# A change to a kernel

A Trainium2 kernel in raw Bass. Each change is traced through the code before it is run; then its result is given, and at the end why.

## The inputs

From the reference program:

~~~python
D_MODEL = 1024
BATCH = 1
SEQ = 512
DEPTH = 1
CTX_LEN = 256
GRID_W = 64
EPS = 1e-6
N_ATTN_HEADS = 8
ATTN_DH = 64
ATTN_DV = 2 * ATTN_DH
ATTN_QK_DIM = N_ATTN_HEADS * 2 * ATTN_DH
ATTN_V_DIM = N_ATTN_HEADS * ATTN_DV
ATTN_SCALE = ATTN_DH ** -0.5
ATTN_QBLOCK = 128
ROPE_THETA = 10000.0
ROPE_AXIS_DIM = ATTN_DH // 2
D_SSD = D_MODEL
SSD_HEADDIM = 64
SSD_HEADS = D_SSD // SSD_HEADDIM
SSD_GROUPS = 4
SSD_HPG = SSD_HEADS // SSD_GROUPS
SSD_STATE = 128
SSD_CONV_W = 3
SSD_CHUNK = 64
XBC_DIM = D_SSD + 2 * SSD_GROUPS * SSD_STATE
IN_SPLITS = (ATTN_QK_DIM, 2 * ATTN_QK_DIM, 2 * ATTN_QK_DIM + ATTN_V_DIM, 2 * ATTN_QK_DIM + ATTN_V_DIM + D_SSD, 2 * ATTN_QK_DIM + ATTN_V_DIM + D_SSD + XBC_DIM, 2 * ATTN_QK_DIM + ATTN_V_DIM + D_SSD + XBC_DIM + 2 * SSD_HEADS)
IN_COLS = IN_SPLITS[-1] + 2 * D_MODEL
N_EXPERTS = 64
EXPERT_FF = 256
SHARED_FF = 256
TOP_K = 8
N_EXPERT_GROUPS = 8
TOPK_GROUPS = 4
ROUTED_SCALE = 2.5
MOE_BLOCK = 128
DEPTH_2 = 2
HEAD_DIM = 64
def setup_inputs(seed=0):
    out = dict(first_inputs(seed))
    for name, value in second_inputs(seed + 1).items():
        if name != "x":
            out[name + "_2"] = value
    return out
def setup_inputs(seed=0):
    import zlib
    import numpy as np
    out = dict(_drawn_inputs(seed))
    spreads = {}
    factors = {'lam_k2': 2.92, 'd_skip': 2.817, 'conv_b_2': 4.95}
    for name, (base, spread) in spreads.items():
        noise = np.random.default_rng([zlib.crc32(name.encode()), seed]).standard_normal(out[name].shape)
        drawn = base * np.exp(spread * noise) if base else spread * noise
        out[name] = jnp.asarray(drawn.astype(out[name].dtype))
    for name, factor in factors.items():
        out[name] = (out[name] * factor).astype(out[name].dtype)
    return out
~~~

## The kernel

This version passes the check below. Parts that the changes do not touch are left out, as marked.

~~~python
import itertools
import numpy as np
import concourse.bass as bass
from concourse import mybir
from contextlib import ExitStack
F32 = mybir.dt.float32
ACT = mybir.ActivationFunctionType
ALU = mybir.AluOpType
AX = mybir.AxisListType.X
P = 128
D = 1024
KD = D // P
SEQ = 512
NT = SEQ // P
CTX = 256
# ... lines 16 to 23 left out
        self.sem, self.n = sem, 0
# ... lines 25 to 41 left out
        self.ps = ctx.enter_context(nc.psum_tensor("banks", [P, 8, GW], F32))
# ... lines 43 to 73 left out
    def sem(self, name):
        self.uid += 1
        s = self.nc.alloc_semaphore(f"{name}_{self.uid}")
        self.sems.append(s)
        return s
# ... lines 79 to 93 left out
        for at, k, w, src in parts:
# ... lines 95 to 114 left out
class SplitRing:
# ... lines 116 to 141 left out
    def ahead(self, sp, tiles, pairs=()):
        first = len(self.sizes)
        for i, pair in enumerate(pairs):
# ... lines 145 to 148 left out
        tiles, self.early = tiles[self.early:], 0
# ... lines 150 to 191 left out
    def low(self, c, dve):
# ... lines 193 to 199 left out
        high, low = self.pair(n)
        c.nc.vector.tensor_tensor(low[:, 0:z], self.raw[n % RAW_SLOTS][:, 0:z], high[:, 0:z].bitcast(F32), ALU.subtract).then_inc(self.low_ready, 1)
# ... lines 202 to 210 left out
def split_stage(c, pairs):
    nc = c.nc
    with ExitStack() as s:
# ... lines 214 to 220 left out
        def _(dve):
            for n, (high, low, values) in enumerate(pairs):
                dve.wait_ge(rounded, n + 1)
                nc.vector.tensor_tensor(low, values, high.bitcast(F32), ALU.subtract)
# ... lines 225 to 236 left out
class Begun:
    def __init__(self, h, pairs):
        self.h, self.pairs, self.slots = h, pairs, []
    def half(self, c, pe, i, z):
        if z == 0 and i % 2 == 0:
            self.slots.append(c.split.take(pe))
        slot, tok = self.slots[i // 2], slice(z * FT, (z + 1) * FT)
        for k in range(KD):
            at = (2 * k + i % 2) * P
            last = mm3(c, c.ps[:, i, tok], [x[:, at:at + P] for x in slot], [x[:, k, tok] for x in self.h], k == 0, k == KD - 1)
# ... lines 247 to 253 left out
        at = (2 * k + v) * P
        return mm3(c, c.ps[:, v], [x[:, at:at + P] for x in self.slot], [x[:, k] for x in self.h], k == 0, k == KD - 1)
def turned_block(c, t, k, order):
    blk = c.ps[:, 2 * (t % 2) + k // 4, (k % 4) * P:(k % 4 + 1) * P]
    return order(blk) if order else blk
# ... lines 259 to 301 left out
KA = A_W // P
B_HEADS = 16
DH = 64
FF = 2816
KF = FF // P
FT = 256
def dilated_attention(c, triples, pair, tiles):
    nc = c.nc
    J = len(triples)
    with ExitStack() as s:
# ... lines 312 to 316 left out
        total = c.sb(s, "sums", [P, 3])
        share = c.sb(s, "shares", [P, 3])
        scored = c.sem("jt_scored")
# ... lines 320 to 330 left out
        def scores(i):
            return c.ps[:, 2 * (i % 2):2 * (i % 2) + 2].rearrange("p b n -> p (b n)")[:, 0:A_W]
# ... lines 333 to 342 left out
        def _(pe):
            for i in range(J + 3):
                if i < J:
                    if i >= 2:
                        pe.wait_ge(masked, i - 1)
                    for at, w, q, k in triples[i]["scores"]:
                        last = nc.tensor.matmul(scores(i)[:, at:at + w], q, k, start=True, stop=True)
                    last.then_inc(scored, 1)
                if 0 <= i - 3 < J:
# ... lines 352 to 356 left out
                    for g, (p0, values) in enumerate(triples[j]["values"]):
                        for x, (b, v) in enumerate(values):
# ... lines 359 to 390 left out
        def _(dve):
            for i in range(J + 4):
                if i < J:
                    z = slice(i % 3, i % 3 + 1)
                    dve.wait_ge(scored, i + 1)
# ... lines 396 to 398 left out
                    nc.vector.tensor_tensor_reduce(pr[:, i % 3], scores(i), triples[i]["mask"], 1.0, 4 * NEG, ALU.add, ALU.max, top[:, z]).then_inc(masked, 1)
                    dve.wait_ge(masked, i + 1)
                    nc.vector.tensor_scalar(nm[:, z], top[:, z], -DH ** -0.5, None, ALU.mult).then_inc(biased, 1)
                if 0 <= i - 1 < J:
                    j = i - 1
                    z = slice(j % 3, j % 3 + 1)
# ... lines 405 to 410 left out
                if 0 <= i - 4 < J and (i - 4) % 2:
                    n = (i - 4) // 2
                    dve.wait_ge(highs, n + 1)
                    nc.vector.tensor_tensor(dst(1, n), drained(n), dst(0, n).bitcast(F32), ALU.subtract).then_inc(lows, 1)
                if i == J // 2:
                    c.split.low_ahead(c, dve)
def project_heads(c, jobs, src, ahead=None, given=None, spare=(), scratch=None, pool_work=None, beside=None, tables=None, late=None, first=None, begun=None, opened=None):
    nc = c.nc
    ready = len(begun.pairs) if begun else 0
    works = [(n, w) for n, (_, ws) in enumerate(jobs) for w in ws]
    ropes = [w for _, w in works if w["rope"]]
    place = [sum(bool(v["rope"]) == bool(w["rope"]) for _, v in works[:i]) for i, (_, w) in enumerate(works)]
    first_of = [sum(len(v) for _, v in jobs[:n]) for n in range(len(jobs))]
    with ExitStack() as s:
        parts = given or (c.sb(s, "src_high", [P, KD, SEQ], F32R), c.sb(s, "src_low", [P, KD, SEQ], F32R))
        pieces = range(0) if given else range(2)
# ... lines 427 to 456 left out
        def _(pe):
# ... lines 458 to 468 left out
            if pieces:
                pe.wait_ge(src_low, 2)
            for n, (_, ws) in enumerate(jobs):
# ... lines 472 to 498 left out
        def _(act):
            for x in pieces:
# ... lines 501 to 503 left out
            for i, (job, w) in enumerate(works):
# ... lines 505 to 521 left out
        def _(dve):
            for x in pieces:
                dve.wait_ge(src_high, x + 1)
                nc.vector.tensor_tensor(parts[1][:, 4 * x:4 * x + 4], src[:, 4 * x:4 * x + 4], parts[0][:, 4 * x:4 * x + 4].bitcast(F32), ALU.subtract).then_inc(src_low, 1)
            c.split.low(c, dve)
            r = -1
            for i, (job, w) in enumerate(works):
# ... lines 529 to 546 left out
class Rows:
# ... lines 548 to 554 left out
    def root(self, c, pool, t):
        at = slice(t, t + 1)
# ... lines 557 to 560 left out
class Turn:
    def __init__(self, c, row, xg, rs, rooted, banks, high, low):
        self.row, self.xg, self.rs, self.rooted, self.banks, self.high, self.low = row, xg, rs, rooted, banks, high, low
# ... lines 564 to 585 left out
    def low_out(self, c, dve, t):
        for h in range(2):
            dve.wait_ge(self.highs, 2 * t + h + 1)
            c.nc.vector.tensor_tensor(self.low(t, h), self.half(c, t, h), self.high(t, h).bitcast(F32), ALU.subtract).then_inc(self.lows, 1)
class Residual:
# ... lines 591 to 607 left out
    def root(self, c, pool, t):
        at = slice(t, t + 1)
# ... lines 610 to 787 left out
def final_product(c, pe, res, place, n):
    weights = []
    def product(t, hf):
        tok = slice(t * P, (t + 1) * P)
        if t == 0:
            weights.append(group_weights(c, pe, n, hf == 0))
        high, low = weights[hf]
        for j in range(n):
            last = mm3(c, c.ps[:, 2 * t + hf], (place[0][:, j, tok], place[1][:, j, tok]), (high[:, j], low[:, j]),
# ... lines 797 to 804 left out
def project_norm(c, w, groups, lhs, gain, scratch, rows_of, ahead, begun, rows_late=None):
    nc = c.nc
    with ExitStack() as s:
# ... lines 808 to 818 left out
        def _(pe):
            for i, (g, n) in enumerate(groups[:-1]):
                for hf in range(2):
                    high, low = group_weights(c, pe, n)
                    for t in range(NT):
                        tok = slice(t * P, (t + 1) * P)
                        for j in range(n):
                            mm3(c, c.ps[:, 2 * t + hf], (lhs[0][:, g + j, tok], lhs[1][:, g + j, tok]), (high[:, j], low[:, j]),
# ... lines 827 to 847 left out
def ffn(c, l, big, src, gain, next_rows, ahead, early, store, opened, following):
    nc, t = c.nc, c.t
    w_up, w_down = t["w_up_2"][l], t["w_down_2"][l]
    with ExitStack() as s:
# ... lines 852 to 857 left out
        columns = c.sb(s, "tap_columns", [P, 4, 2 * KF])
# ... lines 859 to 898 left out
        def _(pe):
# ... lines 900 to 911 left out
            for i, (first, n) in enumerate(DOWN[:-1]):
                high_part, low_part = parts_of(i)
                pe.wait_ge(lhs_low, i + 1)
                for hf in range(2):
                    high, low = group_weights(c, pe, n)
                    for tile in (2, 3, 0, 1):
                        if i == 0 and hf == 0:
                            pe.wait_ge(convd, 2 * (KF - 1, KF, KF - 2, KF - 2)[tile])
                        tok = slice(tile * P, (tile + 1) * P)
                        for j in range(n):
                            last = mm3(c, c.ps[:, 2 * tile + hf], (high_part[:, j, tok], low_part[:, j, tok]), (high[:, j], low[:, j]),
# ... lines 923 to 981 left out
        def _(dve):
            def lhs_part(i):
# ... lines 984 to 986 left out
                nc.vector.tensor_tensor(low, gT[:, first:first + n], high.bitcast(F32), ALU.subtract).then_inc(lhs_low, 1)
# ... lines 988 to 1044 left out
class ForgetBeside:
    def __init__(self, c, s, fx, t, lf):
# ... lines 1047 to 1051 left out
        self.ready, self.summed, self.parted = c.sem("forget_ready"), c.sem("forget_summed"), c.sem("forget_parted")
# ... lines 1053 to 1073 left out
    def act(self, act, i):
# ... lines 1075 to 1080 left out
        if i == 6:
            act.wait_ge(self.summed, 1)
            c.nc.scalar.activation(fx.chigh[:], c.ps[0:3 * B_HEADS, 4], ACT.Copy).then_inc(self.parted, 1)
    def dve(self, dve, i, left):
# ... lines 1085 to 1092 left out
        if i == 4:
            dve.wait_ge(self.ready, 3)
            for n in (0, 2):
                c.nc.vector.scalar_tensor_tensor(lf[:, :, n * B_HEADS:(n + 1) * B_HEADS], fx.z, 0.0, fx.e, ALU.min, ALU.subtract).then_inc(self.ready, 1)
# ... lines 1097 to 1099 left out
        if i == 8:
            dve.wait_ge(self.parted, 1)
            c.nc.vector.tensor_copy(fx.cT[0:B_HEADS], fx.chigh[0:B_HEADS].bitcast(F32))
            r = slice(2 * B_HEADS, 3 * B_HEADS)
            c.nc.vector.tensor_tensor(fx.cT[r], c.ps[r, 4], fx.chigh[r].bitcast(F32), ALU.subtract)
class FoxRoom:
    PB = 5
    def __init__(self, c, big, rows, qT, kT, vp):
        self.qT, self.kT, self.vp = qT, kT, vp
        W = KD * SEQ
        self.pT = big[:, 0:W].rearrange("p (k n) -> p k n", k=KD)
        self.qp = [c.over(big, "q_parts_even", [P, 2, 2, SEQ], F32R, 2 * W), c.over(big, "q_parts_odd", [P, 2, 2, SEQ], F32R, W)]
# ... lines 1112 to 1123 left out
        at = c.split.highs % 2
# ... lines 1125 to 1127 left out
    def clear(self, c, pool, p):
        c.nc.gpsimd.memset(self.qp[p][:].bitcast(F32), 0.0).then_inc(self.cleared, 1)
    def prepare(self, c, pool, f):
        qp, kp, done = self.qp[f % 2], self.kp[f % 2], self.prepared
        first, second = slice(0, DH), slice(DH, P)
# ... lines 1133 to 1135 left out
        c.nc.gpsimd.tensor_copy(qp[first, 0, 0], self.qT[first, f]).then_inc(done, 1)
        pool.wait_ge(done, 6 * f + 2)
        c.nc.gpsimd.tensor_copy(qp[second, 1, 0], self.qT[second, f]).then_inc(done, 1)
        pool.wait_ge(done, 6 * f + 3)
        c.nc.gpsimd.tensor_tensor(kp[:, 1], self.kT[:, f], kp[:, 0].bitcast(F32), ALU.subtract).then_inc(done, 1)
        c.nc.gpsimd.tensor_tensor(qp[first, 0, 1], self.qT[first, f], qp[first, 0, 0].bitcast(F32), ALU.subtract).then_inc(done, 1)
        pool.wait_ge(done, 6 * f + 5)
        c.nc.gpsimd.tensor_tensor(qp[second, 1, 1], self.qT[second, f], qp[second, 1, 0].bitcast(F32), ALU.subtract).then_inc(done, 1)
# ... lines 1144 to 1152 left out
def fox(c, t, room):
    nc = c.nc
    U = B_HEADS * NT
    PB = room.PB
    room.more(c)
    pT, qp, kp, pr, vp = room.pT, room.qp, room.kp, room.pr, room.vp
    oT = [c.rounded(room.kT), c.rounded(room.qT)]
    with ExitStack() as s:
        nm = c.sb(s, "minus_max", [P, 4])
        l = c.sb(s, "sums", [P, PB])
        scored = c.sem("fox_scored")
# ... lines 1164 to 1172 left out
        def scores(n):
            return c.ps[:, n % 4, 0:(n % NT + 1) * P]
# ... lines 1175 to 1178 left out
        def _(pool):
# ... lines 1180 to 1182 left out
            for f in range(2, KD):
                pool.wait_ge(scored, 8 * (f - 1))
                room.prepare(c, pool, f)
        @block.tensor
        def _(pe):
            for n in range(U + 5):
                if n < U:
# ... lines 1190 to 1196 left out
                    q = [qp[f % 2][:, half, x, i * P:W] for x in range(2)]
                    k = [kp[f % 2][:, x, 0:W] for x in range(2)]
                    nc.tensor.matmul(scores(n), q[0], k[0], start=True, stop=False)
                    nc.tensor.matmul(scores(n), q[0], k[1], start=False, stop=False)
                    nc.tensor.matmul(scores(n), q[1], k[0], start=False, stop=False)
                    nc.tensor.matmul(scores(n), room.pick_r[:, h], room.cT[:, 0:W], start=False, stop=False)
                    nc.tensor.matmul(c.ps[:, n % 4, i * P:W], room.ident_r[:], room.causal_r[:], start=False, stop=True).then_inc(scored, 1)
# ... lines 1204 to 1223 left out
        def _(act):
            for n in range(U + 6):
                if n < U:
# ... lines 1227 to 1230 left out
                    nc.scalar.activation(pr[n % PB][:, 0:W], scores(n), ACT.Exp, bias=nm[:, n % 4:n % 4 + 1],
# ... lines 1232 to 1248 left out
        def _(dve):
            for n in range(U + 7):
                if n < U:
                    dve.wait_ge(scored, n + 1)
                    if n >= 4:
                        dve.wait_ge(expd, n - 3)
                    nc.vector.tensor_reduce(nm[:, n % 4:n % 4 + 1], scores(n), AX, ALU.max, negate=True).then_inc(maxed, 1)
# ... lines 1256 to 1263 left out
                if j >= 0 and j % 8 == 7:
                    f = j // 8
                    dve.wait_ge(highed, f + 1)
                    nc.vector.tensor_tensor(oT[1][:, f], c.ps[:, 6 + f % 2], oT[0][:, f].bitcast(F32), ALU.subtract).then_inc(left, 1)
# ... lines 1268 to 1270 left out
def block2(c, out, y_dram, acc):
# ... lines 1272 to 1275 left out
    def four(k0, tile):
        return slice(k0, k0 + 4), slice(tile * P, (tile + 1) * P)
    def own_banks(tile, h):
        return 2 * tile + h
    with ExitStack() as s2:
# ... lines 1281 to 1305 left out
        with ExitStack() as s:
# ... lines 1307 to 1311 left out
            with ExitStack() as sa:
                qT = c.sb(sa, "qT", [P, KA, SEQ])
# ... lines 1314 to 1329 left out
                for dst, off in ((qT, 0), (kT, A_W)):
# ... lines 1331 to 1342 left out
                for cc in range(4):
                    own = slice(cc * P, (cc + 1) * P)
                    for hd in range(4):
                        p0 = DH * (hd % 2)
                        wide, near, far = [(qT[p0:p0 + DH, x // 2, own], kT[p0:p0 + DH, x // 2]) for x in (hd, hd + 4, hd + 8)]
                        value = lambda x, b: v[:, b, x * DH:(x + 1) * DH]
                        triples.append(dict(
                            scores=[(0, SEQ, wide[0], wide[1]), (SEQ, P, near[0], near[1][:, own]), (SEQ + P, P, far[0], far[1][:, own])],
# ... lines 1351 to 1353 left out
            place = [c.sb(s, f"{name}_{i}", [P, n]) for i, (name, n) in enumerate(
# ... lines 1355 to 1362 left out
        with ExitStack() as s:
# ... lines 1364 to 1374 left out
            with ExitStack() as sa:
                qT = c.sb(sa, "qT", [P, KD, SEQ])
                kT = c.sb(sa, "kT", [P, KD, SEQ])
                lf = c.sb(sa, "log_forget", [P, NT, 3 * B_HEADS])
                kv = [c.over(big, f"kv_{x}", [P, KD, SEQ], F32R, i * KD * SEQ) for i, x in enumerate(("high", "low"))]
# ... lines 1380 to 1393 left out
                q_jobs = features(t["w_q_b_2"][0], 0, qT, DH ** -0.5)
                k_jobs = features(kvf, 0, kT, 1.0)
                room = FoxRoom(c, big, rows, qT, kT, vp)
# ... lines 1397 to 1426 left out
def constants():
# ... lines 1428 to 1432 left out
    tok = np.concatenate([np.arange(SEQ)[r::4] for r in range(4)])
    rel = tok[:, None] - tok[None, :]
# ... lines 1435 to 1445 left out
    ang = tok.astype(np.float32)[None, :] * inv[:, None]
# ... lines 1447 to 1458 left out
    row = (np.arange(SEQ) // 64).astype(np.float32)
# ... lines 1460 to 1475 left out
class EarlyExperts:
# ... lines 1477 to 1482 left out
    def load(self, c, sp):
        t = c.t
        sp.dma_start(self.router, cols(t["w_router"][0], 0, EXPERTS)).then_inc(self.router_in, 16)
        for v, name in enumerate(("w_sh_gate", "w_sh_up")):
# ... lines 1487 to 1493 left out
        low = c.sb(s1, "h_low", [P, KD, SEQ])
# ... lines 1495 to 1516 left out
def front(c, h, hc, low, lowc, lam, cond, subln, ssd_gain, yT, xt, btok, bT, cT, taps, bias, loads, conv_first):
    nc, t = c.nc, c.t
    flat = lambda a: a[:].rearrange("p a b -> p (a b)")
    with ExitStack() as s:
# ... lines 1521 to 1527 left out
        columns = spare[:, 0:COLUMNS]
# ... lines 1529 to 1658 left out
        def _(pool):
            for n, (a, z) in enumerate(((0, 2), (2, NT), (NT, TC))):
# ... lines 1661 to 1666 left out
        def _(dve):
# ... lines 1668 to 1694 left out
            def parts(k):
# ... lines 1696 to 1702 left out
                nc.vector.tensor_tensor(h[1][:, k], tmp[:, k % 2], h[0][:, k].bitcast(F32), ALU.subtract).then_inc(lows, 1)
                dve.wait_ge(tmps, 2 * k + 2)
                dve.wait_ge(highs, 2 * k + 2)
                nc.vector.tensor_tensor(hc[1][:, k], tmpc[:, k % 2], hc[0][:, k].bitcast(F32), ALU.subtract).then_inc(lows, 1)
# ... lines 1707 to 1752 left out
            L(nc.vector.tensor_tensor(lam[:], le[:, 1:2], le[:, 0:1], ALU.subtract))
            nc.vector.tensor_scalar(lam[:], lam[:], -LAM_INIT, None, ALU.add)
def ssd(c, s0, w_in, h, hc, xt, yT, first):
# ... lines 1756 to 1768 left out
    with ExitStack() as s:
        btok = c.sb(s, "B_tokens", [P, TC, SSD_G * P])
        with ExitStack() as b:
# ... lines 1772 to 1785 left out
            with ExitStack() as bb:
# ... lines 1787 to 1799 left out
                def _(pe):
# ... lines 1801 to 1811 left out
                    for half in range(2):
                        out = c.ps[:, 1 + half, 0:18 * SSD_H].rearrange("p (t n) -> p t n", t=3)
                        for n, (m, c0, w) in enumerate(((LE, 0, 16), (GT, 0, 16), (GE, 16, 16), (LT, 16, 16), (ONES, 0, 32))):
# ... lines 1815 to 1819 left out
                def _(act):
                    c.split.high(c, act)
                    nc.scalar.activation(arow[:], arow[:], ACT.Exp).then_inc(step, 1)
                    for n, (bank, a, z) in enumerate(((3, 0, CTX), (4, CTX, CTX + SEQ))):
# ... lines 1824 to 1864 left out
        with ExitStack() as b:
# ... lines 1866 to 1887 left out
            def _(act):
                act.wait_ge(wt_ready, 2)
                for i in range(1, len(plan), 2):
# ... lines 1891 to 1893 left out
                    for hd in range(SSD_H):
                        at = slice(hd * SSD_P, (hd + 1) * SSD_P)
# ... lines 1896 to 1913 left out
            def _(pe):
                for i, (d, ch, _, _) in enumerate(plan):
# ... lines 1916 to 1926 left out
            def _(dve):
# ... lines 1928 to 1930 left out
                for i, (d, ch, to, frm) in enumerate(plan):
# ... lines 1932 to 1945 left out
    with ExitStack() as s:
# ... lines 1947 to 1968 left out
        U = len(units)
# ... lines 1970 to 1973 left out
        def _(pool):
            def root(j):
                at = slice(j, j + 1)
# ... lines 1977 to 1990 left out
        def _(pe):
            for i in range(U + 1):
                if i < U:
# ... lines 1994 to 1999 left out
                    tok = slice(tile * P, (tile + 1) * P)
                    nc.tensor.matmul(c.ps[:, b, 0:P], bT[:, g, CTX + tile * P:CTX + (tile + 1) * P], cT[:, g, tok], start=True, stop=True)
                    nc.tensor.matmul(c.ps[:, b + 1], tri[:, GT], spin[:, i % 3, 0], start=True, stop=True)
                    nc.tensor.matmul(c.ps[:, b + 2], tri[:, LT], spin[:, i % 3, 1], start=True, stop=True)
                    for d in range(2):
                        last = nc.tensor.matmul(c.ps[:, b + 3, d * GP:(d + 1) * GP], cT[:, g, tok], hs[d][:, tile, g * GP:(g + 1) * GP],
                                                start=True, stop=True)
                    last.then_inc(done, 1)
                if i:
# ... lines 2009 to 2011 left out
                    for hd in range(HG):
                        at = slice(hd * SSD_P, (hd + 1) * SSD_P)
# ... lines 2014 to 2017 left out
                if i < U:
# ... lines 2019 to 2021 left out
                    for k in range(KD):
                        last = mm3(c, c.ps[:, 4 * (i % 2) + 1, 0:GP], [a[:, k, tok] for a in h], [a[:, k] for a in w], k == 0, k == KD - 1)
# ... lines 2024 to 2098 left out
def conv_project(c, w_in, h, hc, xt, bT, cT, btok, taps, bias, scratch):
    nc = c.nc
    N = 16
    ALL = CTX + SEQ
    parts = lambda i: ((0, CTX), (CTX, ALL)) if i < 12 else ((CTX, ALL),)
    with ExitStack() as s:
        c.split.buffers(c, s)
        ua, xf = (scratch[:, i * 2 * ALL:(i + 1) * 2 * ALL].rearrange("p (i n) -> p i n", n=ALL) for i in range(2))
# ... lines 2107 to 2132 left out
                            last = mm3(c, bank(i, a), [part[:, k] for part in w], [part[:, k] for part in (hc if a == 0 else h)], k == 0, k == KD - 1)
                    last.then_inc(done, 1)
                if i and i - 1 < 12:
                    j = i - 1
                    pe.wait_ge(silud, j + 1)
                    if j >= 2:
                        pe.wait_ge(taken_v, j - 1)
                        pe.wait_ge(taken_a, j - 1)
                    for tile in range(TC):
                        last = nc.tensor.transpose(c.ps[:, 4 + 2 * (j % 2) + tile // 4, (tile % 4) * P:(tile % 4 + 1) * P],
                                                   feature(j)[:, tile * P:(tile + 1) * P], c.ident[:])
                    last.then_inc(turned, 1)
            warm(c, 2, 14)
        def tokens(j, a, z):
            return xt[:, a:z, j * P:(j + 1) * P] if j < 8 else btok[:, a:z, (j - 8) * P:(j - 7) * P]
        @block.scalar
        def _(act):
            c.split.high(c, act)
            for i in range(N + 2):
                if i + 1 < N:
                    c.split.high(c, act)
                if i < N:
                    act.wait_ge(done, i + 1)
                    if i >= 2:
                        act.wait_ge(silud, i - 1)
                    for a, z in parts(i):
                        last = nc.scalar.activation(ua[:, i % 2, a:z], bank(i, a), ACT.Identity, scale=taps[:, 1, i:i + 1], bias=bias[:, i:i + 1])
                    last.then_inc(begun, 1)
                    act.wait_ge(convd, i + 1)
                    if 2 <= i < 8:
                        act.wait_ge(turned, i - 1)
                    a = 0 if i < 12 else CTX
                    nc.scalar.activation(feature(i), ua[:, i % 2, a:], ACT.Silu).then_inc(silud, 1)
                if i and i - 1 < 12:
                    j = i - 1
                    act.wait_ge(turned, j + 1)
                    nc.scalar.activation(tokens(j, 4, 6), c.ps[:, 5 + 2 * (j % 2), 0:2 * P].rearrange("p (t n) -> p t n", n=P), ACT.Copy).then_inc(taken_a, 1)
        @block.vector
        def _(dve):
            c.split.low(c, dve)
            for i in range(N + 1):
                if i + 1 < N:
                    c.split.low(c, dve)
                if i < N:
                    dve.wait_ge(begun, i + 1)
                    for a, z in parts(i):
                        src = bank(i, a)
                        last = nc.vector.scalar_tensor_tensor(ua[:, i % 2, a + 1:z], src[:, 0:z - a - 1], taps[:, 0, i:i + 1], ua[:, i % 2, a + 1:z], ALU.mult, ALU.add)
                    last.then_inc(back, 1)
                    dve.wait_ge(back, i + 1)
                    for a, z in parts(i):
                        src = bank(i, a)
                        last = nc.vector.scalar_tensor_tensor(ua[:, i % 2, a:z - 1], src[:, 1:z - a], taps[:, 2, i:i + 1], ua[:, i % 2, a:z - 1], ALU.mult, ALU.add)
                    last.then_inc(convd, 1)
                if i and i - 1 < 12:
                    j = i - 1
                    dve.wait_ge(turned, j + 1)
                    nc.vector.tensor_copy(tokens(j, 0, 4), c.ps[:, 4 + 2 * (j % 2)].rearrange("p (t n) -> p t n", n=P)).then_inc(taken_v, 1)
def diff_attention(c, w_in, h, hc, lam, o_low, o_parts, gcol, hc_flat):
    nc, t = c.nc, c.t
    ALL = CTX + SEQ
    with ExitStack() as s:
        ss = c.sb(s, "sum_squares", [P, 2, 4 * NT])
        second = [a[:, 4:8].rearrange("p k n -> p (k n)") for a in o_parts]
        scratch = c.gate[:].rearrange("p i d -> p (i d)")
        with ExitStack() as sa:
            rope = c.sb(sa, "rope", [P, 2, SEQ])
            rot = c.sb(sa, "rotation", [P, P])
            landed = c.sem("rope_landed")
            def tables(sp):
                sp.dma_start(rope[:], t["rope1"].rearrange("a p n -> p a n")).then_inc(landed, 16)
                sp.dma_start(rot[:], t["rot1"]).then_inc(landed, 16)
            opened = [Opened(h) for _ in range(2)]
            for hh in range(2):
                with ExitStack() as sh:
                    qT = c.sb(sh, "qT", [P, 4, SEQ])
                    kT = c.sb(sh, "kT", [P, 4, ALL])
                    v = c.sb(sh, "v", [P, TC, GW])
                    parts = list(zip(h, hc))
                    turns = (rope[:, 0], rope[:, 1], rot[:])
# ... lines 2213 to 2222 stand in the diff
                            nc.gpsimd.tensor_copy(kh[:, f], kT[:, f]).then_inc(parted, 1)
                            pool.wait_ge(parted, f + 1)
                            nc.gpsimd.tensor_tensor(kl[:, f], kT[:, f], kh[:, f].bitcast(F32), ALU.subtract)
                    def work(out, rope, f, context, scale=1.0):
                        return dict(m=P, n=CTX if context else SEQ, out=out, rope=rope, scale=scale,
                                    lhs=lambda w, src, k: w[:, k * FT2 + (f % 2) * P:k * FT2 + (f % 2 + 1) * P],
                                    rhs=lambda w, src, k: src[1 if context else 0][:, k])
                    def token_work(tile, n):
                        src_at, t0 = (1, tile) if tile < NC else (0, tile - NC)
                        return dict(m=P, n=FT2, out=v[:, tile, n * FT2:(n + 1) * FT2], rope=None,
                                    lhs=lambda w, src, k: src[src_at][:, k, t0 * P:(t0 + 1) * P],
                                    rhs=lambda w, src, k: w[:, k * FT2:(k + 1) * FT2])
                    jobs = []
                    for n in range(2):
                        jobs.append(([(KD, FT2, cols(w_in, Q0 + hh * GW + n * FT2, FT2))], [work(qT[:, f], turns, f, False, 64 ** -0.5) for f in (2 * n, 2 * n + 1)]))
                    for n in range(2):
                        jobs.append(([(KD, FT2, cols(w_in, K0 + hh * GW + n * FT2, FT2))],
                                     [work(kT[:, f, CTX:], turns, f, False) for f in (2 * n, 2 * n + 1)] +
                                     [work(kT[:, f, 0:CTX], None, f, True) for f in (2 * n, 2 * n + 1)]))
                    for n in range(2):
                        jobs.append(([(KD, FT2, cols(w_in, V0 + hh * GW + n * FT2, FT2))], [token_work(tile, n) for tile in range(TC)]))
                    if hh == 0:
                        c.split.lend(second)
                    project_heads(c, jobs, None, given=parts, scratch=scratch[:, 0:3 * GW].rearrange("p (i n) -> p i n", n=GW),
                                  pool_work=part_keys, tables=(tables, landed, 32) if hh == 0 else None, opened=opened[0] if hh else None)
                    if hh == 0:
                        following = [[(KD, FT2, cols(w_in, c0 + GW + n * FT2, FT2))] for c0 in (Q0, K0) for n in range(2)]
                        c.split.lend(second)
                    else:
                        following = merge_tiles(c)
                        c.split.lend(hc_flat)
                    diff_units(c, hh, qT, qp, kh, kl, v, o_low, o_parts, ss[:, hh], lam, gcol, scratch, following, opened[hh])
    return opened[1]
def diff_units(c, hh, qT, qp, kh, kl, v, o_low, o_parts, ss, lam, gcol, scratch, following, opened):
    nc = c.nc
# ... lines 2258 to 2264 stand in the diff
        sq = scratch[:, 2 * ALL:2 * ALL + P]
        ob = scratch[:, 2 * ALL + P:2 * ALL + 4 * P].rearrange("p (i n) -> p i n", n=P)
        o_high, o_low_r = o_parts
        mx = c.sb(s, "minus_maxima", [P, 2, 2])
# ... lines 2269 to 2276 stand in the diff
        turned = c.sem("du_turned")
        copied = c.sem("du_copied")
        summed = c.sem("du_summed")
        squared = c.sem("du_squared")
        boxed = c.sem("du_boxed")
        lifted, rooted, scaled = c.sem("du_lifted"), c.sem("du_rooted"), c.sem("du_scaled")
        out_turned, out_full, out_high = c.sem("du_out_turned"), c.sem("du_out_full"), c.sem("du_out_high")
        out_low = c.sem("du_out_low")
        block = s.enter_context(nc.Block())
        def place(to, j):
            tile, h = units[j]
            return to[:, 4 * hh + h, tile * P:(tile + 1) * P]
        @block.sync
        def _(sp):
            c.split.ahead(sp, following)
        def scores(i):
            return c.ps[:, 3 * (i % 2):3 * (i % 2) + 3].rearrange("p b n -> p (b n)")
        steps = [(v2, k) for v2 in range(2) for k in range(KD - 1)]
        OPENS = {U: steps[0:5], U + 1: steps[5:10], U + 2: steps[10:]}
        @block.gpsimd
# ... lines 2297 to 2303 stand in the diff
                nc.gpsimd.tensor_tensor(ss[:, at], ss[:, at], c.half[:, 0:1], ALU.pow).then_inc(rooted, 1)
            def low(j):
                pool.wait_ge(out_high, j + 1)
# ... lines 2307 to 2326 stand in the diff
                if 0 <= i - 5 < U:
                    root(i - 5)
                if i >= 8:
# ... lines 2330 to 2343 stand in the diff
                nc.tensor.transpose(c.ps[:, 7, 3 * P:4 * P], ob[:, m % 3], c.ident[:]).then_inc(out_turned, 1)
            for i in range(U + 6):
                j = i - 3
                if 0 <= j < U:
                    pe.wait_ge(mixed, j + 1)
                    if j:
                        pe.wait_ge(squared, j)
                    if j >= 4:
                        pe.wait_ge(out_full, j - 3)
                    for b in range(TC):
# ... lines 2354 to 2363 stand in the diff
                        opened.take(c, pe)
                    for v2, k in OPENS[i]:
                        opened.step(c, v2, k)
                if j >= U:
                    pe.wait_ge(boxed, U)
                    pe.wait_ge(out_full, j - 3)
                    turn_out(j - 3)
                elif j >= 0:
                    h = units[j][1]
                    pe.wait_ge(copied, j + 1)
                    if j >= 3:
                        turn_out(j - 3)
# ... lines 2376 to 2383 stand in the diff
                act.wait_ge(out_turned, m + 1)
                nc.scalar.activation(place(o_low, m), c.ps[:, 7, 3 * P:4 * P], ACT.Copy, scale=gcol[:]).then_inc(out_full, 1)
            def high_out(m):
                act.wait_ge(out_full, m + 1)
                nc.scalar.activation(place(o_high, m), place(o_low, m), ACT.Copy).then_inc(out_high, 1)
            for i in range(1, U + 6):
                j, e = i - 3, i - 1
                if 0 <= j < U:
                    act.wait_ge(turned, j + 1)
                    if j >= 2:
                        act.wait_ge(summed, j - 1)
                    nc.scalar.activation(prT[:, j % 2].rearrange("p t n -> p (t n)"), c.ps[:, 6:8].rearrange("p b n -> p (b n)")[:, 0:ALL], ACT.Copy).then_inc(copied, 1)
                if e < U:
                    act.wait_ge(maxed, e + 1)
                    if e >= 3:
                        act.wait_ge(turned, e - 2)
                    for m in range(2):
                        nc.scalar.activation(pr[:, e % 3, m], scores(e)[:, m * ALL:(m + 1) * ALL], ACT.Exp, bias=mx[:, e % 2, m:m + 1],
                                             accum_out=ls[:, e % 3, m:m + 1]).then_inc(expd, 1)
                if 0 <= j < U:
                    act.wait_ge(summed, j + 1)
                    if j:
                        act.wait_ge(squared, j)
                    if j >= 3:
                        act.wait_ge(out_turned, j - 2)
                    nc.scalar.activation(ob[:, j % 3], c.ps[:, 7, 2 * P:3 * P], ACT.Copy, scale=rl[:, j % 4, 0:1]).then_inc(boxed, 1)
                if j >= 3:
                    take_out(j - 3)
                if 0 <= j < U:
                    act.wait_ge(boxed, j + 1)
                    nc.scalar.activation(sq, ob[:, j % 3], ACT.Square, scale=P ** -0.5, accum_out=ss[:, j:j + 1]).then_inc(squared, 1)
                if j >= 3:
                    high_out(j - 3)
                if i == U - 4:
                    c.split.high_ahead(c, act)
        @block.vector
        def _(dve):
            L = lambda ins: c.vlink(dve, ins)
            for i in range(1, U + 5):
                e, k, m = i - 1, i - 2, i - 5
                if m >= 0:
                    dve.wait_ge(rooted, m + 1)
                    nc.vector.tensor_scalar(ob[:, m % 3], ob[:, m % 3], ss[:, m:m + 1], None, ALU.mult).then_inc(scaled, 1)
                if e < U:
                    dve.wait_ge(scored, e + 1)
                    if e >= 2:
                        dve.wait_ge(expd, 2 * (e - 1))
                    nc.vector.tensor_reduce(mx[:, e % 2], scores(e).rearrange("p (m n) -> p m n", n=ALL), AX, ALU.max, negate=True).then_inc(maxed, 1)
                if 0 <= k < U:
                    dve.wait_ge(expd, 2 * k + 2)
                    if k >= 4:
                        dve.wait_ge(squared, k - 3)
                    L(nc.vector.reciprocal(rl[:, k % 4], ls[:, k % 3]))
                    L(nc.vector.scalar_tensor_tensor(ratio[:, k % 2:k % 2 + 1], rl[:, k % 4, 1:2], lam[:], ls[:, k % 3, 0:1], ALU.mult, ALU.mult))
                    nc.vector.scalar_tensor_tensor(pr[:, k % 3, 0], pr[:, k % 3, 1], ratio[:, k % 2:k % 2 + 1], pr[:, k % 3, 0], ALU.mult, ALU.add).then_inc(mixed, 1)
                if i == U - 3:
                    c.split.low_ahead(c, dve)
def merge_tiles(c):
    t = c.t
    w_in, w_attn, w_ssd = t["w_in"][0], t["w_branch_attn"][0], t["w_branch_ssd"][0]
    return [[(KD, P, cols(src, c0 + i * P, P)) for src, c0 in kind] for i in range(KD)
            for kind in (((w_in, G0), (w_in, G0 + D)), ((w_attn, 0), (w_ssd, 0)))]
def merge(c, w_in, h, yT, o_parts, cond, early, opened):
    nc, t = c.nc, c.t
    with ExitStack() as s:
        mT = c.sb(s, "mergedT", [P, KD, SEQ])
        x_back = c.sem("x_back")
        with ExitStack() as b:
            y_plain = c.sb(b, "y_high", [P, KD, SEQ])
            branch = [o_parts, (c.rounded(y_plain), c.rounded(yT))]
            y_halves = halves(branch[1], yT)
            c.split.buffers(c, b)
            y_high, y_low = c.sem("mg_y_high"), c.sem("mg_y_low")
            sg = c.sb(b, "sigmoids", [P, 2, SEQ])
            tmp = c.sb(b, "gated_ssd", [P, SEQ])
            ones = c.sb(b, "ones", [P, P])
            rs = c.sb(b, "rstd", [P, NT])
            free = y_plain[:].rearrange("p (i a) n -> p i (a n)", a=2)
            groups = [(0, 4), (4, 4)]
            pieces = [slice(0, 4), slice(4, KD - 1), slice(KD - 1, KD)]
# ... lines 2464 to 2486 left out
            def _(pool):
                for j in range(STEPS):
                    if j == 2:
                        for i, kind in enumerate((2, 5)):
# ... lines 2491 to 2495 left out
                for i, name in enumerate(("g_post_mix", "g_post_ffn")):
# ... lines 2497 to 2501 left out
            def _(pe):
# ... lines 2503 to 2536 left out
                for hf in range(2):
# ... lines 2538 to 2541 left out
                    for tile in range(NT):
                        if hf == 0 and tile == 2:
                            pe.wait_ge(left, KD)
                        tok = slice(tile * P, (tile + 1) * P)
                        for j in range(4):
                            mm3(c, c.ps[:, 2 * tile + hf], [a[:, j, tok] for a in o_parts], (high[:, j], low[:, j]), j == 0, False)
                pe.wait_ge(m_low, len(pieces))
                tail.pe(pe, final_product(c, pe, res, [a[:, 4:8] for a in o_parts], 4))
            @block.scalar
            def _(act):
# ... lines 2552 to 2567 left out
                for n, at in enumerate(pieces):
# ... lines 2569 to 2575 left out
            def _(dve):
                L = lambda ins: c.vlink(dve, ins)
                def m_part(n):
                    at = pieces[n]
                    dve.wait_ge(m_high, n + 1)
                    nc.vector.tensor_tensor(o_parts[1][:, at], mT[:, at], o_parts[0][:, at].bitcast(F32), ALU.subtract).then_inc(m_low, 1)
# ... lines 2582 to 2612 left out
                for i in range(KD):
                    c.split.low(c, dve)
                    if i == 0:
                        for n, (high, low, values) in enumerate(y_halves):
                            dve.wait_ge(y_high, n + 1)
                            nc.vector.tensor_tensor(low, values, high.bitcast(F32), ALU.subtract).then_inc(y_low, 1)
# ... lines 2619 to 2663 left out
def experts(c, s, h_dram, table, y_dram, acc, early):
# ... lines 2665 to 2671 left out
    two = lambda name, shape, dt=F32: [c.sb(s, f"{name}{p}", shape, dt) for p in range(2)]
# ... lines 2673 to 2702 left out
    at = used[0]
# ... lines 2704 to 2726 left out
    def load_gate_up(sp, n):
        i = n % SETS
        for v, (w, sem) in enumerate(((gate_w, gate_in), (up_w, up_in))):
# ... lines 2730 to 2732 left out
    def ahead(sp):
        for i, m in enumerate((0, 3, 4)):
# ... lines 2735 to 2758 left out
    logits, scored, turned, copied, stored = (c.sem(f"ro_{n}") for n in ("logits", "scored", "turned", "copied", "stored"))
# ... lines 2760 to 2765 left out
    COLUMNS = (slice(0, 2), slice(2, 4), slice(4, 6), slice(6, N))
# ... lines 2767 to 2777 left out
    with ExitStack() as sb:
# ... lines 2779 to 2783 left out
        def _(sp):
# ... lines 2785 to 2792 left out
            def later_gate_up(p, e):
                for v, w in enumerate((gate_w, up_w)):
# ... lines 2795 to 2937 left out
        def _(pe):
# ... lines 2939 to 3009 left out
            for n in range(N + 1):
# ... lines 3011 to 3031 left out
                if n:
# ... lines 3033 to 3037 left out
                    for hf in range(2):
                        for k in range(2):
                            cut = slice(hf * GW, (hf + 1) * GW)
# ... lines 3041 to 3090 left out
        def _(act):
            x_bank = c.ps[:, 5:7].rearrange("p b (k n) -> p (b k) n", n=P)
            y_bank = c.ps[:, 3:5].rearrange("p b n -> p (b n)")
            def round_gate_up(n):
# ... lines 3095 to 3097 left out
                for v, landed in enumerate((gate_in, up_in)):
# ... lines 3099 to 3121 left out
            nc.scalar.activation(sg.rearrange("p t e -> p (t e)"), c.ps[:, 1, 0:NT * E], ACT.Sigmoid).then_inc(scored, 1)
# ... lines 3123 to 3187 left out
        def _(dve):
            x_bank = c.ps[:, 5:7].rearrange("p b (k n) -> p (b k) n", n=P)
            hid_bank = c.ps[:, 2, 0:2 * P].rearrange("p (k n) -> p k n", n=P)
            def part_gate_up(n):
                i = n % SETS
                for v in range(2):
                    dve.wait_ge(gu_rounded, 2 * n + v + 1)
                    nc.vector.tensor_tensor(gu_low[i][:, v], gu[i][:, v], gu_high[n % 2][:, v].bitcast(F32), ALU.subtract).then_inc(gu_parted, 1)
            def part_x(n):
                dve.wait_ge(x_rounded, n + 1)
                nc.vector.tensor_tensor(x_low[n % 2][:], x_bank, x_high[n % 2][:].bitcast(F32), ALU.subtract).then_inc(x_parted, 1)
# ... lines 3199 to 3202 left out
            dve.wait_ge(scored, 1)
# ... lines 3204 to 3255 left out
            L(V.scalar_tensor_tensor(start, c.ps[:, 0, 4 * E:5 * E], float(E - 1), iota[:, 0:E], ALU.add, ALU.subtract))
# ... lines 3257 to 3295 left out
            for n in range(N + 1):
                if n:
                    m = n - 1
                    dve.wait_ge(hid_rounded, m + 1)
                    nc.vector.tensor_tensor(hid_low[m % 2][:], hid_bank, hid_high[m % 2][:].bitcast(F32), ALU.subtract).then_inc(hid_parted, 1)
                if n + 1 < N:
                    part_gate_up(n + 1)
                if n < N:
# ... lines 3304 to 3308 left out
                    nc.vector.tensor_tensor(wd_low[n % SETS], wd[n % SETS], wd_high[n % 2][:].bitcast(F32), ALU.subtract).then_inc(d_parted, 1)
# ... lines 3310 to 3331 left out
def combine_norm(c, y_dram, acc, turn, rows, load_row, ahead, room):
    nc = c.nc
    HALF = TOP_K // 2
    with ExitStack() as s:
# ... lines 3336 to 3420 left out
        def _(pool):
            def root(t):
                at = slice(t, t + 1)
# ... lines 3424 to 3473 left out
def moe_constants():
    g = np.arange(GROUPS)
    rank = np.concatenate([(g[None, :] < g[:, None]).reshape(-1), np.arange(1, TOP_K + 1)]).astype(np.float32)[None]
    tok = (np.arange(NT)[None, :] * P + np.arange(P)[:, None])
    pay = np.zeros((P, NT, TOP_K, 4), np.int32)
    pay[..., 0] = tok[:, :, None]
    pay[..., 2] = tok[:, :, None] * TOP_K + np.arange(TOP_K)
# ... lines 3481 to 3519 left out
~~~

## The check

Each version is built for the chip and then run in the instruction-level simulator with its race detector on. The run must end, and the outputs must be finite and agree with the reference within bounds. A version can fail by a data race, a semaphore race, a deadlock, NaN or inf, wrong values, a read of memory that it has not written, or a refusal by the build. The simulator fills memory that was never written with NaN and refuses most reads of bytes that still belong to an earlier tile. The race detector takes semaphore waits and drains, with what follows from them, as order. Queue order serves between TensorE's matmuls and transposes, except in the row-tile case below; on another engine it does not order a compute instruction's write after an earlier compute instruction's read, whatever the distance. It also counts as data races, when nothing orders them, two engines on one PSUM bank and 32-partition quadrant, reads included; two matmuls from different row tiles of one tiling mode into one bank and quadrant; and two Pool instructions in which different Q7 cores both read or both write the same 16 partitions, the cores being counted from each operand's start partition. A wait on an engine's compute instruction covers its earlier compute instructions. Most reads of SBUF or PSUM bytes last written under another tensor's name are refused, padding included.

## Change 1, to the kernel above

~~~diff
--- before.py
+++ after.py
@@ -2213,10 +2213,9 @@
                     kl = c.rounded(kT)
                     xr = c.rounded(c.x)[:].rearrange("p t d -> p (t d)")
                     kh = xr[:, 0:4 * ALL].rearrange("p (h n) -> p h n", n=ALL)
-                    qp = xr[:, 4 * ALL:4 * D].rearrange("p (i m x n) -> p i m x n", i=2, m=2, x=2)
+                    qp = xr[:, 4 * ALL:4 * D].rearrange("p (i x n) -> p i x n", i=4, x=2)
                     def part_keys(pool, roped, left):
                         parted = c.sem("keys_parted")
-                        nc.gpsimd.memset(qp.bitcast(F32), 0.0)
                         for f in range(4):
                             pool.wait_ge(roped, 5 + f)
                             pool.wait_ge(left, f + 1)
@@ -2258,7 +2257,7 @@
     ALL = CTX + SEQ
     units = [(tile, h) for tile in range(NT) for h in range(4)]
     U = len(units)
-    first_half, second_half = slice(0, 64), slice(64, P)
+    halves_of = slice(0, 64), slice(64, P)
     with ExitStack() as s:
         pr = c.sb(s, "probs", [P, 3, 2, ALL])
         prT = scratch[:, 0:2 * ALL].rearrange("p (i t n) -> p i t n", i=2, t=TC)
@@ -2269,8 +2268,9 @@
         ls = c.sb(s, "sums", [P, 3, 2])
         rl = c.sb(s, "one_over_sums", [P, 4, 2])
         ratio = c.sb(s, "ratios", [P, 2])
-        padded = c.sem("du_q_padded")
+        parted = c.sem("du_q_parted")
         scored = c.sem("du_scored")
+        closed = c.sem("du_shared_bank_closed")
         maxed = c.sem("du_maxed")
         expd = c.sem("du_exp")
         mixed = c.sem("du_mixed")
@@ -2297,7 +2297,7 @@
         def _(pool):
             def root(j):
                 at = slice(j, j + 1)
-                pool.wait_ge(padded, 4 * min(j + 6, U))
+                pool.wait_ge(parted, 2 * min(j + 6, U))
                 pool.wait_ge(squared, j + 1)
                 nc.gpsimd.tensor_scalar(ss[:, at], ss[:, at], EPS, None, ALU.add).then_inc(lifted, 1)
                 pool.wait_ge(lifted, j + 1)
@@ -2307,20 +2307,18 @@
                 nc.gpsimd.tensor_tensor(place(o_low_r, j), place(o_low, j), place(o_high, j).bitcast(F32), ALU.subtract).then_inc(out_low, 1)
             def parts(i):
                 tile, h = units[i]
-                if i >= 2:
-                    pool.wait_ge(scored, i - 1)
+                if i >= 4:
+                    pool.wait_ge(scored, i - 3)
                 if i >= 6:
                     pool.wait_ge(rooted, i - 5)
                 if i >= 9:
                     pool.wait_ge(out_low, i - 8)
                 tok = slice(tile * P, (tile + 1) * P)
-                for n, (m, r) in enumerate(((0, first_half), (1, second_half))):
-                    if i or n:
-                        pool.wait_ge(padded, 4 * i + n)
-                    nc.gpsimd.tensor_copy(qp[r, i % 2, m, 0], qT[r, h, tok]).then_inc(padded, 1)
-                for n, (m, r) in enumerate(((0, first_half), (1, second_half))):
-                    pool.wait_ge(padded, 4 * i + 2 + n)
-                    nc.gpsimd.tensor_tensor(qp[r, i % 2, m, 1], qT[r, h, tok], qp[r, i % 2, m, 0].bitcast(F32), ALU.subtract).then_inc(padded, 1)
+                if i:
+                    pool.wait_ge(parted, 2 * i)
+                nc.gpsimd.tensor_copy(qp[:, i % 4, 0], qT[:, h, tok]).then_inc(parted, 1)
+                pool.wait_ge(parted, 2 * i + 1)
+                nc.gpsimd.tensor_tensor(qp[:, i % 4, 1], qT[:, h, tok], qp[:, i % 4, 0].bitcast(F32), ALU.subtract).then_inc(parted, 1)
             for i in range(U + 8):
                 if i < U:
                     parts(i)
@@ -2330,14 +2328,19 @@
                     low(i - 8)
         @block.tensor
         def _(pe):
-            def score(i, m, pieces):
+            def scores_of(i):
                 h = units[i][1]
-                high, low = qp[:, i % 2, m, 0], qp[:, i % 2, m, 1]
-                for a, z in pieces:
-                    out = scores(i)[:, m * ALL + a:m * ALL + z]
-                    nc.tensor.matmul(out, high, kh[:, h, a:z], start=True, stop=False, skip_group_check=True)
-                    nc.tensor.matmul(out, high, kl[:, h, a:z], start=False, stop=False, skip_group_check=True)
-                    last = nc.tensor.matmul(out, low, kh[:, h, a:z], start=False, stop=True, skip_group_check=True)
+                near, far = ((0, 0, 512), (0, 512, ALL)), ((1, 0, 256), (1, 256, ALL))
+                order = [(near[0], 0), (far[0], 0), (far[0], 1), (near[0], 1), (far[0], 2), (far[1], 0),
+                         (near[0], 2), (far[1], 1), (near[1], 0), (near[1], 1), (far[1], 2), (near[1], 2)]
+                for (m, a, z), n in order:
+                    r = halves_of[m]
+                    if (m, a, n) == (0, 512, 0):
+                        pe.wait_ge(closed, i + 1)
+                    q, k = ((0, kh), (0, kl), (1, kh))[n]
+                    last = nc.tensor.matmul(scores(i)[:, m * ALL + a:m * ALL + z], qp[r, i % 4, q], k[r, h, a:z], start=n == 0, stop=n == 2)
+                    if (m, a, n) == (1, 0, 2):
+                        last.then_inc(closed, 1)
                 return last
             def turn_out(m):
                 pe.wait_ge(scaled, m + 1)
@@ -2354,10 +2357,10 @@
                         last = nc.tensor.transpose(c.ps[:, 6 + b // 4, (b % 4) * P:(b % 4 + 1) * P], pr[:, j % 3, 0, b * P:(b + 1) * P], c.ident[:])
                     last.then_inc(turned, 1)
                 if i < U:
-                    pe.wait_ge(padded, 4 * i + 4)
+                    pe.wait_ge(parted, 2 * i + 2)
                     if i >= 2:
                         pe.wait_ge(expd, 2 * (i - 1))
-                    score(i, 0, ((0, 512), (512, ALL)))
+                    scores_of(i).then_inc(scored, 1)
                 elif i in OPENS:
                     if i == U:
                         pe.wait_ge(expd, 2 * (U - 1))
@@ -2376,8 +2379,6 @@
                     for b in range(TC):
                         last = nc.tensor.matmul(c.ps[:, 7, 2 * P:3 * P], prT[:, j % 2, b], v[:, b, h * P:(h + 1) * P], start=b == 0, stop=b == TC - 1)
                     last.then_inc(summed, 1)
-                if i < U:
-                    score(i, 1, ((0, 256), (256, ALL))).then_inc(scored, 1)
         @block.scalar
         def _(act):
             def take_out(m):
~~~

### Trace

1. The diff, in order.
 - `qp` view: from (2, 2, 2, 128) to (4 slots, 2 parts, 128) on the same columns of `c.x`.
 - `part_keys`: the memset of `qp` goes.
 - `halves_of` replaces `first_half, second_half`.
 - Semaphore `padded` becomes `parted`; `closed` is new.
 - `root`: waits on `parted`, 2 per unit.
 - `parts`: slot gate `scored, i - 3`; two full-partition Pool operations instead of four half ones.
 - `score` becomes `scores_of`: 12 matmuls of 64 rows, interleaved, one wait on `closed`.
 - PE loop: gate `parted, 2 * i + 2`; all of a unit's scores come before the value product.

2. Shapes. `xr` has 4·1024 = 4096 columns. `kh` takes 4·768 = 3072, leaving 1024. The new split `i=4, x=2` gives n = 128. Slot i%4, part x is [128, 128], the size of `qT[:, h, tok]`. No bytes are added and none overlap `kh`.

3. Does removing the memset leave unwritten bytes that are read? The zeros were needed because each half-filled slot was contracted over all 128 rows. Now `tensor_copy(qp[:, i % 4, 0], ...)` and the subtract into `qp[:, i % 4, 1]` write all 128 partitions of both parts, under the same view of `c.x`. The matmuls read `qp[r, i % 4, q]` after `pe.wait_ge(parted, 2 * i + 2)`. Every byte read is freshly written, so this closes.

4. Counts of `parted`. Unit 0: no wait, copy (1), wait 1, subtract (2). PE waits for 2. Unit 7: wait 14, copy (15), wait 15, subtract (16), PE waits for 16. Unit 15: wait 30, copy 31, subtract 32, PE waits for 32. Root(j) runs at loop trip j+5, after parts(j+5), so 2(j+6) is already issued; for j = 15 the minimum gives 32, the total. The counts fit.

5. Can Pool overwrite a slot that PE still reads? Unit 4 reuses slot 0 and waits for `scored` >= 1, raised by the last matmul of unit 0. Unit 15 uses slot 3 and waits for 12, which is unit 11. The increment sits on `near[1]`, n = 2, the last of the twelve, and a wait on an engine's compute instruction covers its earlier compute instructions, including the other row tile's `far[1]`. The Trainium skill's tensor engine page also states that matmuls start and end in program order. The slot is free.

6. Pool cores. The former halves started at partition 64, which shifted the core count; now source and destination both start at 0, as do `ss` and `place`. The subtract reads the copy's result after `parted, 2 * i + 1`. The copy and subtract are plain SBUF elementwise operations, legal on Pool. Nothing here is unordered.

7. Banks of the scores. For even i the base is bank 0; with ALL = 768: `near[0]` covers columns 0–511, bank 0; `near[1]` 512–767, first half of bank 1; `far[0]` 768–1023, second half of bank 1; `far[1]` 1024–1535, bank 2. Odd units use banks 3, 4, 5. Each piece lies in one bank and is at most 512 wide. Near pieces use rows 0–63, far pieces rows 64–127, so bank 1 (or 4) is shared by two row tiles.

8. Can the two row tiles meet in bank 1? Order: near0·0, far0·0, far0·1, near0·1, far0·2 (raises `closed`), far1·0, near0·2, far1·1, then the wait and near1·0, near1·1, far1·2, near1·2. The test `(m, a, n) == (0, 512, 0)` matches near1·0 exactly; `(1, 0, 2)` matches far0·2 exactly. At unit 0 the wait is `closed` >= 1, at unit 15 it is 16; one increment per unit, issued earlier on the same queue. Increments cannot run ahead, because the next unit's far0·2 is behind this wait. So far0 has finished before near1 begins, and the wait cannot hang. All other interleaved pairs are in different banks.

9. Do the start flags damage sums? The Trainium skill's PSUM page says a first matmul clears the written bits of the whole bank in its quadrants, not the data. Near1·0 clears bank 1 only after far0's three products are complete, and far0's data stays. Banks 0 and 2 hold one group each. Dropping `skip_group_check=True` therefore leaves no two open groups in one bank.

10. Reuse of banks two units later: far0 of unit i+2 (rows 64–127) writes bank 1 after near1 of unit i (rows 0–63), where queue order would not serve. Before it stands `pe.wait_ge(expd, 2 * (i - 1))`; for unit 2 that is 2, both Exp of unit 0. Exp waits on `maxed`, which waits on `scored`, so near1 and both readers are done. For unit 15 it is 28, units 0 to 13. The chain holds.

11. Arithmetic. `((0, kh), (0, kl), (1, kh))[n]` gives high·high, high·low, low·high; n = 0, 1, 2 appear in order for each of the four pieces, with start at 0 and stop at 2. Rows 0–63 of q meet rows 0–63 of k for m = 0, rows 64–127 for m = 1. The padded version added zero products only. The values agree.

12. Legality: operand starts 0 and 64 are allowed row-tile positions, both operands of a matmul use the same `r`, and the output starts at partition 0. F32R with fewer than 128 rows appears also in fox (`room.cT`, 3·16 rows). The Trainium skill does not say anything against F32R at row 64; a small doubt remains.

13. Could moving the m = 1 scores before the value product make a cycle? At trip i PE waits for `parted` of unit i and `expd` of unit i−2, just where m = 0 waited before. Pool's parts(i) needs `rooted` of unit i−6 and `out_low` of unit i−9. Unit i−6 is summed by PE at trip i−3, and unit i−9 is turned at trip i−3, all earlier. The DVE maximum of unit i comes after scaling unit i−4, summed at PE trip i−1. ACT runs Exp of unit j+2 before waiting for `summed` of unit j, and PE's trip j+3 needs only Exp of unit j+1. No cycle.

14. Leftovers: `padded`, `first_half` and `score` appear in no remaining line of `diff_units`. The opened products at trip U still wait for `expd, 2 * (U - 1)`, and transposes and value products stay in banks 6 and 7, apart from the scores.

15. Weighing. The riskiest new access is near1 entering the bank of far0 from another row tile; `pe.wait_ge(closed, i + 1)` orders it inside a unit and the `expd` wait across units. No fault was found in slots, counts, banks or sums. The remaining risk is the row-tiled F32R operand, and the forecast is a pass.

Verdict before the run: it passes the check (chance of passing: 88 in 100).

### Result

The version passed the check. It also gave the right result on a Trainium2 chip.

## Why change 1 passed

A near version failed with a data race:

~~~text
PsumBankConflict: PSUM bank conflict (core 0): PE WRITE(banks) and the earlier PE WRITE(banks) both use PSUM bank 1, partitions 0-31, and nothing orders them: the earlier instruction is PE instruction #2330 and engine PE is only synchronized with PE instructions through #2325. PSUM collision: two Tensor Engine matmuls from different row tiles (stationary operands at SBUF partitions 64 and 0, tiling mode 64x128) write the same PSUM bank quadrant (partitions 0-127 and 0-127) without ordering. The PE array runs different row tiles of one tiling mode concurrently; on trn2 this is NRT error 1004 (PSUM_COLLISION) at 4 or more fp32 columns per matmul and silently wrong sums at 1-2 columns.
[cut]
~~~

From that version to this one:

~~~diff
--- before.py
+++ after.py
@@ -2271,4 +2271,5 @@
         parted = c.sem("du_q_parted")
         scored = c.sem("du_scored")
+        closed = c.sem("du_shared_bank_closed")
         maxed = c.sem("du_maxed")
         expd = c.sem("du_exp")
@@ -2335,6 +2336,10 @@
                 for (m, a, z), n in order:
                     r = halves_of[m]
+                    if (m, a, n) == (0, 512, 0):
+                        pe.wait_ge(closed, i + 1)
                     q, k = ((0, kh), (0, kl), (1, kh))[n]
                     last = nc.tensor.matmul(scores(i)[:, m * ALL + a:m * ALL + z], qp[r, i % 4, q], k[r, h, a:z], start=n == 0, stop=n == 2)
+                    if (m, a, n) == (1, 0, 2):
+                        last.then_inc(closed, 1)
                 return last
             def turn_out(m):
~~~

The change splits the 128-row scores into 64-row products: one softmax map on partitions 0–63, the other on 64–127. Each map is ALL = 768 columns wide, so map 0 ends and map 1 begins inside one bank: columns 512–767 and 768–1023 share bank 1 (bank 4 for odd units). Matmuls from different row tiles then write that bank, and queue order does not serve between row tiles of one tiling mode.

Two lines keep them apart. `last.then_inc(closed, 1)` sits on the third far product of the shared bank, and `pe.wait_ge(closed, i + 1)` stands before the first near product there. The count is one per unit, and the next unit's increment is queued behind this unit's wait, so the wait can be met only by its own unit. Across units, `pe.wait_ge(expd, 2 * (i - 1))` follows the Exp that read the bank.

The near version lacks exactly the semaphore, the wait and the increment. Its message names bank 1, stationary operands at partitions 64 and 0, and tiling mode 64x128. Instruction #2330 is, likely, the third far product of unit 0; the message does not say which product it is. The rule comes from the message and from the PSUM page.

The trace in hindsight. The forecast was right. Step 8 decided it, with steps 7 and 10 giving the bank map and the reuse two units later. Recounted: eight score products precede the first near product of the shared bank, `closed` reaches 1 at unit 0 and 16 at unit 15, and `expd` 28 at unit 15 covers units 0 to 13.

Step 6 is partly false: of the former halves only the second started at partition 64, the first at 0. One claim is unsupported. Step 12: "F32R with fewer than 128 rows appears also in fox (`room.cT`, 3·16 rows)"; the printed product reads `room.cT[:, 0:W]`, and the printed lines write only slices of `fx.cT` and never give its allocated height, so the 48 rows are a guess.

The result settles that step's doubt about F32R at row 64, in the simulator and on the chip.

To carry over. When a matmul is split into row tiles, map each output piece to its PSUM bank; where two row tiles of one tiling mode share a bank and quadrant, look for a wait or an explicit drain between them, since TensorE queue order does not serve there.
